# A change to a kernel

A Trainium2 kernel in Tile for eight cores. Each change is traced through the code before it is run; then its result is given, and at the end why.

## The inputs

From the reference program:

~~~python
D_MODEL = 1024
BATCH = 1
SEQ = 512
DEPTH = 2
N_EVEN = (DEPTH + 1) // 2
N_ODD = DEPTH // 2
EPS = 1e-6
S5_WIDTH = D_MODEL // 2
S5_GROUP = 16
S5_GROUPS = S5_WIDTH // S5_GROUP
S5_STATE = 64
DT_MIN = 1e-3
DT_MAX = 1e-1
SWA_HEADS = 8
SWA_HEAD_DIM = 64
SWA_WIDTH = SWA_HEADS * SWA_HEAD_DIM
DILATED_CONFIGS = ((128, 1), (512, 4), (2048, 16))
SWA_BLOCK = 128
ROPE_THETA = 10000.0
EVEN_IN = S5_WIDTH + 3 * SWA_WIDTH
EVEN_MIX = S5_WIDTH + SWA_WIDTH
MLSTM_HEADS = 8
MLSTM_HEAD_DIM = D_MODEL // MLSTM_HEADS
MLSTM_WIDTH = MLSTM_HEADS * MLSTM_HEAD_DIM
MLSTM_CHUNK = 64
CONV_WIDTH = 4
ODD_IN = 4 * MLSTM_WIDTH + 2 * MLSTM_HEADS
MLP_HIDDEN = 4 * D_MODEL
kernel_name = 'hybrid_s5_dilated_swa_mlstm_trunk'
~~~

The reference program's inputs, by name, type and shape, before any split over the cores:

~~~text
x: bfloat16 [1, 512, 1024]
norm_mix_g: bfloat16 [2, 1024]
norm_mlp_g: bfloat16 [2, 1024]
mlp_w1: bfloat16 [2, 1024, 4096]
mlp_w2: bfloat16 [2, 4096, 1024]
ev_w_in: bfloat16 [1, 1024, 2048]
s5_a_re: bfloat16 [1, 32, 64]
s5_a_im: bfloat16 [1, 32, 64]
s5_log_dt: bfloat16 [1, 32]
s5_b_re: bfloat16 [1, 32, 64, 16]
s5_b_im: bfloat16 [1, 32, 64, 16]
s5_c_re: bfloat16 [1, 32, 16, 64]
s5_c_im: bfloat16 [1, 32, 16, 64]
s5_d: bfloat16 [1, 512]
s5_w_glu: bfloat16 [1, 512, 512]
swa_q_g: bfloat16 [1, 64]
swa_k_g: bfloat16 [1, 64]
ev_w_out: bfloat16 [1, 1024, 1024]
od_w_in: bfloat16 [1, 1024, 4112]
od_b_gates: bfloat16 [1, 16]
od_conv_w: bfloat16 [1, 4, 2048]
od_conv_b: bfloat16 [1, 2048]
od_head_g: bfloat16 [1, 1024]
od_w_out: bfloat16 [1, 1024, 1024]
~~~

## The kernel

This version passes the check below.

~~~python
import math
import numpy as np
import ml_dtypes
import concourse.bass as bass
from concourse import mybir
ALL = ("core_a", "core_b", "hbm")
AF = mybir.ActivationFunctionType
OP = mybir.AluOpType
F32 = mybir.dt.float32
BF = mybir.dt.bfloat16
AX = mybir.AxisListType
GROUPS = [list(range(8))]
EPS = 1e-6
TWO_PI = 6.283185
SIN_SET = "silu_and_others"
GELU_SET = "gelu_apprx_tanh_and_others"
XP = ((0, 2), (2, 4), (4, 6), (6, 8))
PIECES = ((0, 3), (3, 5), (5, 7), (7, 8))
NP = len(PIECES)
def input_shard_spec():
    return {
        "mlp_w1": (None, None, ALL),
        "mlp_w2": (None, ALL, None),
        "s5_a_re": (None, ALL, None),
        "s5_a_im": (None, ALL, None),
        "s5_log_dt": (None, ALL),
        "s5_b_re": (None, ALL, None, None),
        "s5_b_im": (None, ALL, None, None),
        "s5_c_re": (None, ALL, None, None),
        "s5_c_im": (None, ALL, None, None),
        "s5_d": (None, ALL),
        "s5_w_glu": (None, None, ALL),
        "od_head_g": (None, ALL),
    }
def _tables():
    ident = np.eye(128)
    p = np.arange(128)[:, None]
    j = np.arange(512)[None, :]
    mult = lambda d: ((d >= 0) & (d <= 128)) * 1.0 + ((d >= 0) & (d % 4 == 0)) * 1.0 + ((d >= 0) & (d % 16 == 0)) * 1.0
    mb = np.where(mult(p - (j - 384)) > 0, 0.0, -1e30)
    f = np.arange(128)[None, :]
    ctr = np.concatenate([mult(128 * (3 - m) + f - p) for m in range(4)], axis=1)
    rot = np.zeros((128, 128))
    for m in range(128):
        if m % 64 < 32:
            rot[m + 32, m] = -1.0
        else:
            rot[m - 32, m] = 1.0
    blk = (np.arange(128)[:, None] // 64 == np.arange(128)[None, :] // 64) / 64.0
    inv = 10000.0 ** (-np.arange(0, 64, 2) / 64.0)
    ang = inv[np.arange(128) % 32][:, None] * np.arange(512)[None, :]
    tb = np.concatenate([ident, rot, blk], axis=1).astype(ml_dtypes.bfloat16)
    tm = np.concatenate([mb, ctr], axis=1).astype(ml_dtypes.bfloat16)
    um = np.where(f < p, 1e30, 0.0)
    idx = np.concatenate([np.arange(9), 8.0 * np.arange(1, 65)])[None, :] * np.ones((128, 1))
    ti = np.concatenate([um, idx], axis=1).astype(np.float32)
    tf = np.concatenate([np.cos(ang), np.sin(ang)], axis=1).astype(np.float32)
    return tb, tm, ti, tf
def kernel(tc, ins, outs):
    nc = tc.nc
    out = outs[0]
    V, S, G, T, SY = nc.vector, nc.scalar, nc.gpsimd, nc.tensor, nc.sync
    tbl_b, tbl_m, tbl_i, tbl_f = _tables()
    tb_d = nc.inline_tensor(tbl_b, name="ktb")
    tm_d = nc.inline_tensor(tbl_m, name="ktm")
    ti_d = nc.inline_tensor(tbl_i, name="kti")
    tf_d = nc.inline_tensor(tbl_f, name="ktf")
    pid = nc.sync.partition_id()
    with tc.sbuf_pool(name="sb", bufs=1) as sb, tc.psum_pool(name="pp", bufs=1) as pp:
        cnt = [0]
        PERS = ("ye",)
        cur = [sb]
        def open_pool(name):
            guard = tc.sbuf_pool(name=name, bufs=1, reuse_waits="tile")
            cur[0] = guard.__enter__()
            return guard
        SHARED = {"xa3": 1, "xa2": 6, "xa1": 1, "snd3": 1, "snd2": 2, "snd1": 1, "rcv3": 1, "rcv2": 2, "rcv1": 1, "xs3": 1, "xs2": 4, "xs1": 1, "xf3": 1, "xf2": 2, "xf1": 1, "yr": 1, "wout": 2, "rl": 2, "h": 4, "tt": 4, "sq": 1, "ln": 1, "r": 4, "xn": 2, "cm": 4, "cmg": 4, "w1_": 1, "w2_": 1}
        def st(shape, dt=F32, nm="t"):
            cnt[0] += 1
            if nm in SHARED:
                return sb.tile(shape, dt, name=f"{nm}{cnt[0]}", tag=nm, bufs=SHARED[nm])
            pool = sb if nm in PERS else cur[0]
            return pool.tile(shape, dt, name=f"{nm}{cnt[0]}")
        def ps(shape=(128, 512), dt=F32, tag="ps", bufs=8):
            cnt[0] += 1
            return pp.tile(list(shape), dt, name=f"ps{cnt[0]}", tag=tag, bufs=bufs)
        ev = open_pool("ev")
        xt = st([128, 4, 1024], BF, "xt")
        tb = sb.tile([128, tbl_b.shape[1]], BF, name="tb")
        for t in range(4):
            SY.dma_start(out=xt[:, t, :], in_=ins["x"][0, t * 128:(t + 1) * 128, :])
            if t == 0:
                SY.dma_start(out=tb[:], in_=tb_d[:, :])
        idt = sb.tile([128, tbl_i.shape[1]], F32, name="idt")
        G.dma_start(out=idt[:], in_=ti_d[:, :])
        prm = st([16, 128], BF, "prm")
        abf = st([128, 2, 2], BF, "abf")
        prm2 = st([29, 128], BF, "prm2")
        flat = lambda n: ins[n][:, :, :].flatten()
        rows = lambda a: a.rearrange("(r p) -> r p", p=128)
        with nc.allow_non_contiguous_dma(reason="small parameter columns"):
            for i, n in enumerate(("s5_a_re", "s5_a_im")):
                S.dma_start(out=abf[:, i, :], in_=flat(n).rearrange("(j p) -> p j", p=128))
        ldt = st([128, 2], BF, "ldt")
        for g in range(2):
            src = ins["s5_log_dt"][0, :].rearrange("(j g) -> g j", g=2)[g:g + 1, :]
            G.dma_start(out=ldt[g * 64:(g + 1) * 64, :], in_=src.broadcast_to([64, 2]))
        G.dma_start(out=prm[0:16, :], in_=rows(ins["norm_mix_g"][:, :].flatten()))
        braw = st([128, 2, 2, 16], BF, "braw")
        craw = st([64, 2, 2, 64], BF, "craw")
        for i, n in enumerate(("re", "im")):
            G.dma_start(out=craw[:, i, 0, :], in_=ins["s5_c_" + n][0, :, :, :].rearrange("g c s -> (g c) s"))
        for i, n in enumerate(("re", "im")):
            G.dma_start(out=braw[:, i], in_=ins["s5_b_" + n][:, :, :, :].flatten().rearrange("(j p c) -> p j c", p=128, c=16))
        G.dma_start(out=prm2[27:28, 0:64], in_=ins["swa_q_g"][0:1, :])
        G.dma_start(out=prm2[27:28, 64:128], in_=ins["swa_k_g"][0:1, :])
        for h in range(2):
            G.dma_start(out=prm2[28:29, h * 64:(h + 1) * 64], in_=ins["s5_d"][0:1, :])
        win = st([128, 8, 256], BF, "win")
        wsrc = ins["ev_w_in"][0, :, :].rearrange("(k p) c -> p k c", p=128)
        for i, b0 in ((2, 0), (3, 1536), (0, 512), (1, 1024)):
            SY.dma_start(out=win[:, :, i * 64:(i + 1) * 64], in_=wsrc[:, :, bass.ds(pid * 64 + b0, 64)])
        SY.dma_start(out=prm2[0:16, :], in_=rows(ins["norm_mlp_g"][:, :].flatten()))
        SY.dma_start(out=prm2[16:17, :], in_=ins["od_head_g"][0:1, :])
        for i in range(2):
            SY.dma_start(out=prm2[17 + 5 * i:21 + 5 * i, :], in_=ins["od_conv_w"][0, :, bass.ds(pid * 128 + 1024 * i, 128)])
            SY.dma_start(out=prm2[21 + 5 * i:22 + 5 * i, :], in_=ins["od_conv_b"][0:1, bass.ds(pid * 128 + 1024 * i, 128)])
        tf = st([128, tbl_f.shape[1]], F32, "tf")
        SY.dma_start(out=tf[:], in_=tf_d[:, :])
        tm = st([128, tbl_m.shape[1]], BF, "tm")
        SY.dma_start(out=tm[:], in_=tm_d[:, :])
        xo = st([64, 1024], BF, "xo")
        SY.dma_start(out=xo[:], in_=ins["x"][0, bass.ds(pid * 64, 64), :])
        ident, rot0, blk64 = tb[:, 0:128], tb[:, 128:256], tb[:, 256:384]
        maskb, ctr = tm[:, 0:512], tm[:, 512:1024].rearrange("p (m f) -> p m f", m=4)
        cosr, sinr = tf[:, 0:512], tf[:, 512:1024]
        um, idx = idt[:, 0:128], idt[:, 128:201]
        DEP = mybir.DependencyInfo(mybir.DependencyClass.Sync, mybir.DependencyReason.DATA)
        chain = []
        def load(o, i, after=None, depth=3):
            d = SY.dma_start(out=o, in_=i)
            if after is not None:
                tc.add_manual_dep(d.ins, after.ins.name, DEP, reason="phase gate")
            if len(chain) >= depth:
                tc.add_manual_dep(d.ins, chain[-depth].ins.name, DEP, reason="few loads in flight")
            chain.append(d)
        def load_wout(w, src, halves, after):
            n = 128 // halves
            for r in range(0, 8, halves):
                for h in range(halves):
                    a = h * 512 + r * n
                    load(w[h * n:(h + 1) * n, r:r + halves, :], src[a:a + n * halves, :].rearrange("(r p) d -> p r d", p=n), after)
        def load_w1(l, after):
            w1 = st([128, 8, 512], BF, "w1_")
            for h in range(4):
                load(w1[:, h * 2:(h + 1) * 2], ins["mlp_w1"][l, h * 256:(h + 1) * 256, :].rearrange("(k p) f -> p k f", p=128), after)
            return w1
        def load_w2(l, after):
            w2 = st([128, 4, 1024], BF, "w2_")
            for h in range(4):
                load(w2[:, h], ins["mlp_w2"][l, h * 128:(h + 1) * 128, :], after)
            return w2
        prT = sb.tile([128, 20], F32, name="prT")
        pr2 = sb.tile([128, 29], F32, name="pr2")
        gbf = sb.tile([128, 4, 8], BF, name="gbf")
        ones = sb.tile([128, 128], BF, name="ones")
        V.memset(ones[:], 1.0)
        onesm = sb.tile([128, 128], BF, name="onesm")
        V.memset(onesm[:], 1.0 / 128.0)
        epsb = sb.tile([128, 1], F32, name="epsb")
        V.memset(epsb[:], EPS)
        lneps = sb.tile([128, 1], F32, name="lneps")
        V.memset(lneps[:], math.log(EPS))
        on32 = sb.tile([128, 128], F32, name="on32")
        V.memset(on32[:], 1.0)
        MAN = {mybir.EngineType.PE, mybir.EngineType.Activation, mybir.EngineType.DVE}
        def coll(o, i, **kw):
            with tc.collective(replica_groups=GROUPS, shared_outs=[o], sems=1) as cc:
                (recv,) = cc.sems
                inc = cc.remote_dma_broadcast_einops(o, i, remote_sem=recv, **kw)
                cc.wait_inc(recv, inc, acquire=[o])
        def fold_gain(E, w, g, a=0, b=8):
            for k in range(a, b):
                E.tensor_scalar(out=w[:, k], in0=w[:, k], scalar1=g[:, k:k + 1], scalar2=None, op0=OP.mult)
        NOSYNC = mybir.DependencyInfo(mybir.DependencyClass.NoSync, mybir.DependencyReason.DATA)
        def table(after, name="natural_log_exp_and_others"):
            t = nc.scalar.preload_act_table_set(name)
            if after is not None:
                tc.add_manual_dep(t.ins, after.ins.name, NOSYNC, reason="table order")
            return t
        sq_box = []
        def rms(xT, power):
            sq = st([128, 8, 64], BF, "sq")
            sq_box.append(sq)
            S.activation(out=sq[:], in_=xT[:], func=AF.Square)
            p = ps((128, 64))
            for k in range(8):
                T.matmul(p[:], ones[:], sq[:, k, :], start=(k == 0), stop=(k == 7))
            ln = st([128, 64], F32, "ln")
            S.activation(out=ln[:], in_=p[:], func=AF.Ln, scale=1.0 / 1024, bias=epsb[:])
            r = st([128, 64], F32, "r")
            S.activation(out=r[:], in_=ln[:], func=AF.Exp, scale=power)
            return r
        def warm(n):
            p = ps()
            for _ in range(n):
                T.matmul(p[:, 0:384], ident, tb[:], start=True, stop=True)
        def bcast(cc, sem, o, i, **kw):
            return cc.remote_dma_broadcast_einops(o, i, remote_sem=sem, **kw)
        def xa_set(pieces):
            return [st([128, 8, b - a, 64], BF, f"xa{b - a}") for a, b in pieces]
        def block(outs_, sems):
            return tc.collective(replica_groups=GROUPS, shared_outs=outs_, sems=sems)
        PAT_X = dict(repeat="R p b f -> S p R b f")
        PAT_Y = dict(rearrange="R p S f -> S p R f")
        def rhs(xa, k, pieces=XP):
            for i, (a, b) in enumerate(pieces):
                if a <= k < b:
                    return xa[i][:, :, k - a, :]
        def v8(p):
            return p.rearrange("p (r f) -> p r f", r=8)
        xbd = st([128, 2, 2, 8, 64], BF, "xbd")
        clb = st([128, 2, 2, 9, 64], BF, "clb")
        V.memset(xbd[:], 0.0)
        V.memset(clb[:], 0.0)
        va = st([128, 4, 128], BF, "va")
        V.memset(va[:, :, 0:64], 1.0)
        wglu = sb.tile([128, 8, 64], BF, name="wglu")
        V.memset(wglu[64:128], 0.0)
        dd = st([128, 64], BF, "dd")
        V.memset(dd[:], 0.0)
        xaT = st([128, 4, 8, 128], BF, "xaT")
        def cmul(E, orr, oi, a_r, a_i, b_r, b_i, shape, neg_im=False):
            t = [st(shape, F32, "cmg" if E is G else "cm") for _ in range(4)]
            E.tensor_mul(t[0][:], a_r, b_r)
            E.tensor_mul(t[1][:], a_i, b_i)
            E.tensor_sub(orr, t[0][:], t[1][:])
            E.tensor_mul(t[2][:], a_r, b_i)
            E.tensor_mul(t[3][:], a_i, b_r)
            if neg_im:
                E.tensor_add(t[2][:], t[2][:], t[3][:])
                E.tensor_scalar(out=oi, in0=t[2][:], scalar1=-1.0, scalar2=0.0, op0=OP.mult, op1=OP.add)
            else:
                E.tensor_add(oi, t[2][:], t[3][:])
        def x_transpose(t):
            p = ps((128, 8, 128), BF)
            for k in range(8):
                T.transpose(p[:, k, :], xt[:, t, k * 128:(k + 1) * 128], ident)
            return p
        def x_evac(t, p):
            V.tensor_copy(out=xaT[:, t], in_=p[:])
        def gram(t):
            for k in range(8):
                T.matmul(gr[:, t, :], xaT[:, t, k, :], xaT[:, t, k, :], start=(k == 0), stop=(k == 7))
        manual = tc.manual_schedule(engines=MAN)
        manual.__enter__()
        table(None)
        pw0 = ps()
        for _ in range(14):
            T.matmul(pw0[:, 0:128], ones[:], ones[:], start=True, stop=True)
        gr = ps((128, 4, 128))
        p0 = x_transpose(0)
        a32 = st([128, 3, 2], F32, "a32")
        V.tensor_copy(out=a32[:, 2, :], in_=ldt[:])
        V.tensor_copy(out=a32[:, 0:2, :], in_=abf[:])
        dt = st([128, 2], F32, "dt")
        S.activation(out=dt[:], in_=a32[:, 2, :], func=AF.Exp)
        gmix = [prT[:, 4:12], prT[:, 12:20]]
        gbf0 = gbf[:, 0, :]
        p1 = x_transpose(1)
        pprm1 = ps((128, 64), BF)
        T.transpose(pprm1[:, 0:16], prm[:], ident[0:16, 0:16])
        p2 = x_transpose(2)
        k0, k1, k2, kr, ki = (st([128, 2], F32, "kk") for _ in range(5))
        x_evac(0, p0)
        ar = st([128, 2], F32, "ar")
        V.tensor_mul(ar[:], a32[:, 0, :], dt[:])
        th = st([128, 2], F32, "th")
        V.scalar_tensor_tensor(out=th[:], in0=a32[:, 1, :], scalar=1.0 / (2 * math.pi), in1=dt[:], op0=OP.mult, op1=OP.mult)
        ex = st([128, 2, 9], F32, "ex")
        for j in range(2):
            S.activation(out=ex[:, j, :], in_=idx[:, 0:9], func=AF.Exp, scale=ar[:, j:j + 1])
        table(None, SIN_SET)
        ph = st([128, 2, 2, 73], F32, "ph")
        for j in range(2):
            V.tensor_scalar(out=ph[:, 0, j, :], in0=idx, scalar1=th[:, j:j + 1], scalar2=None, op0=OP.mult)
        V.tensor_scalar(out=ph[:, 1], in0=ph[:, 0], scalar1=0.25, scalar2=None, op0=OP.add)
        rd = st([128, 2, 2, 73], F32, "rd")
        MAGIC = 12582912.0
        V.tensor_scalar(out=rd[:], in0=ph[:], scalar1=MAGIC, scalar2=MAGIC, op0=OP.add, op1=OP.subtract)
        V.tensor_sub(ph[:], ph[:], rd[:])
        sc = st([128, 2, 2, 73], F32, "sc")
        S.activation(out=sc[:], in_=ph[:], func=AF.Sin, scale=TWO_PI)
        V.tensor_copy(out=prT[:, 4:20], in_=pprm1[:, 0:16])
        V.tensor_copy(out=gbf0, in_=gmix[0])
        x_evac(1, p1)
        p3 = x_transpose(3)
        x_evac(2, p2)
        V.tensor_mul(k0[:], a32[:, 0, :], a32[:, 0, :])
        V.tensor_mul(k1[:], a32[:, 1, :], a32[:, 1, :])
        V.tensor_add(k0[:], k0[:], k1[:])
        V.reciprocal(out=k2[:], in_=k0[:])
        S.activation(out=xaT[:, 3], in_=p3[:], func=AF.Copy)
        G.tensor_copy(out=craw[:, :, 1, :], in_=craw[:, :, 0, :])
        wuv = win[:, :, 128:256]
        for h in range(2):
            G.tensor_tensor(out=wuv[:, 4 * h:4 * h + 4], in0=win[:, 4 * h:4 * h + 4, 128:256], in1=gbf0[:, 4 * h:4 * h + 4].unsqueeze(2).broadcast_to([128, 4, 128]), op=OP.mult)
        gram(0)
        gram(1)
        pc = ps((128, 2, 64), BF)
        for i in range(2):
            T.transpose(pc[:, i, :], craw[:, i].rearrange("p a b -> p (a b)"), ident[0:64, 0:64])
        cc32 = st([128, 2, 2, 16], F32, "cc32")
        for g in range(2):
            S.activation(out=cc32[g * 64:(g + 1) * 64], in_=pc[g * 64:(g + 1) * 64].rearrange("p i (j g c) -> p i j g c", j=2, g=2)[:, :, :, g, :], func=AF.Copy)
        whi = st([128, 8, 128], BF, "whi")
        table(None)
        lp = st([128, 2, 2, 9], F32, "lp")
        V.tensor_mul(lp[:, 0], ex[:], sc[:, 1, :, 0:9])
        V.tensor_mul(lp[:, 1], ex[:], sc[:, 0, :, 0:9])
        gram(2)
        gram(3)
        rho = st([128, 2, 2, 64], F32, "rho")
        rotc, rots = sc[:, 1, :, 9:73], sc[:, 0, :, 9:73]
        lpb = lambda i, a, b: lp[:, i, :, a:b].unsqueeze(3).broadcast_to([128, 2, b - a, 16])
        bbb = lambda i, n: i.unsqueeze(2).broadcast_to([128, 2, n, 16])
        clc = st([128, 2, 2, 9, 16], BF, "clc")
        cmul(G, clc[:, 0], clc[:, 1], lpb(0, 0, 9), lpb(1, 0, 9), bbb(cc32[:, 0], 9), bbb(cc32[:, 1], 9), [128, 2, 9, 16], neg_im=True)
        lr1 = st([128, 2], F32, "lr1")
        V.tensor_scalar(out=lr1[:], in0=lp[:, 0, :, 1], scalar1=-1.0, scalar2=None, op0=OP.add)
        li = lp[:, 1, :, 1]
        k3, k4 = st([128, 2], F32, "k3"), st([128, 2], F32, "k4")
        V.tensor_mul(k1[:], li, a32[:, 1, :])
        V.tensor_mul(k3[:], li, a32[:, 0, :])
        V.tensor_mul(k0[:], lr1[:], a32[:, 0, :])
        V.tensor_mul(k4[:], lr1[:], a32[:, 1, :])
        V.tensor_add(kr[:], k0[:], k1[:])
        V.tensor_sub(ki[:], k3[:], k4[:])
        V.tensor_mul(kr[:], kr[:], k2[:])
        V.tensor_mul(ki[:], ki[:], k2[:])
        gm = cur[0].tile([128, 4, 128], F32, name="gm", tag="f2", bufs=2)
        V.tensor_tensor(out=gm[:], in0=gr[:], in1=ident.unsqueeze(1).broadcast_to([128, 4, 128]), op=OP.mult)
        bb = st([128, 2, 2, 16], F32, "bb")
        bc2 = lambda a: a.unsqueeze(2).broadcast_to([128, 2, 16])
        b32 = st([128, 2, 2, 16], F32, "b32")
        V.tensor_copy(out=b32[:], in_=braw[:])
        cmul(V, bb[:, 0], bb[:, 1], bc2(kr[:]), bc2(ki[:]), b32[:, 0], b32[:, 1], [128, 2, 16])
        for k in (6, 7):
            V.tensor_scalar(out=whi[:, k], in0=win[:, k, 0:128], scalar1=gmix[0][:, k:k + 1], scalar2=None, op0=OP.mult)
        xc = st([128, 2, 2, 8, 16], BF, "xc")
        cmul(V, xc[:, 0], xc[:, 1], lpb(0, 0, 8), lpb(1, 0, 8), bbb(bb[:, 0], 8), bbb(bb[:, 1], 8), [128, 2, 8, 16])
        for g in range(2):
            h = slice(g * 64, (g + 1) * 64)
            for j in range(2):
                c0 = (2 * j + g) * 16
                V.tensor_copy(out=xbd[h, :, j, :, c0:c0 + 16], in_=xc[h, :, j])
                clb_i = G.tensor_copy(out=clb[h, :, j, :, c0:c0 + 16], in_=clc[h, :, j])
        for k in range(5):
            S.activation(out=whi[:, k], in_=win[:, k, 0:128], func=AF.Copy, scale=gmix[0][:, k:k + 1])
        v4 = lambda p: p.rearrange("p (t f) -> p t f", t=4)
        pu = ps()
        for k in range(4):
            m0 = T.matmul(v4(pu[:]), wuv[:, k, :], xaT[:, :, k, :], start=(k == 0), stop=False)
        prb = ps()
        T.matmul(prb[:], on32[:], gm[:].rearrange("p t f -> p (t f)"), start=True, stop=True)
        rb0t = st([128, 512], F32, "rb0t")
        S.activation(out=rb0t[:], in_=prb[:], func=AF.Ln, scale=1.0 / 1024, bias=epsb[:])
        S.activation(out=rb0t[:], in_=rb0t[:], func=AF.Exp, scale=-0.5)
        rb0 = rb0t[:]
        S.activation(out=whi[:, 5], in_=win[:, 5, 0:128], func=AF.Copy, scale=gmix[0][:, 5:6])
        for k in range(4, 8):
            T.matmul(v4(pu[:]), wuv[:, k, :], xaT[:, :, k, :], start=False, stop=(k == 7))
        def make_wlo(E, a, b):
            for k in range(a, b):
                E.scalar_tensor_tensor(out=wlo[:, k], in0=win[:, k, 0:128], scalar=gmix[0][:, k:k + 1], in1=whi[:, k], op0=OP.mult, op1=OP.subtract)
        wst = st([64, 2, 2, 8, 128], BF, "wst")
        uv = st([128, 512], BF, "uv")
        wlo = st([128, 8, 128], BF, "wlo")
        pk = ps()
        pq = ps()
        for k in range(8):
            T.matmul(v4(pq[:]), whi[:, k, :], xaT[:, :, k, :], start=(k == 0), stop=False)
        pws = {}
        V.tensor_mul(uv[:], pu[:], rb0)
        for n, (i, j) in enumerate(((0, 0), (1, 0), (0, 1), (1, 1))):
            pws[i, j] = ps((64, 8, 128), BF)
            for l in range(8):
                T.transpose(pws[i, j][:, l, :], xbd[:, i, j, 7 - l, :], ident)
            if n % 2 == 0:
                V.tensor_copy(out=wst[:, i, j], in_=pws[i, j][:])
            else:
                S.activation(out=wst[:, i, j], in_=pws[i, j][:], func=AF.Copy)
        make_wlo(V, 0, 4)
        wl32 = cur[0].tile([128, 4, 128], F32, name="wl32", tag="f2", bufs=2)
        G.tensor_tensor(out=wl32[:], in0=win[:, 4:8, 0:128], in1=gmix[0][:, 4:8].unsqueeze(2).broadcast_to([128, 4, 128]), op=OP.mult)
        G.tensor_tensor(out=wlo[:, 4:8], in0=wl32[:], in1=whi[:, 4:8], op=OP.subtract)
        load(wglu[0:64], ins["s5_w_glu"][0, :, :].rearrange("(r p) c -> p r c", p=64), m0)
        wout_e = st([128, 8, 1024], BF, "wout")
        load_wout(wout_e, ins["ev_w_out"][0, :, :], 2, m0)
        w1_0 = load_w1(0, m0)
        w2_0 = load_w2(0, m0)
        pprm2 = ps((128, 64), BF)
        T.transpose(pprm2[:, 0:29], prm2[:], ident[0:29, 0:29])
        V.tensor_copy(out=pr2[:], in_=pprm2[:, 0:29])
        gmlp = [pr2[:, 0:8], pr2[:, 8:16]]
        for i in range(2):
            z = G.tensor_copy(out=rho[:, i], in_=ex[:, :, 8:9].broadcast_to([128, 2, 64]))
            tc.add_manual_dep(z.ins, clb_i.ins.name, NOSYNC, reason="after the S5 constants")
        G.memset(rho[:, :, :, 0:1], 0.0)
        V.tensor_scalar(out=dd[0:64, :], in0=ident[0:64, 0:64], scalar1=pr2[0:64, 28:29], scalar2=None, op0=OP.mult)
        g32 = st([128, 1], F32, "g32")
        V.tensor_copy(out=g32[64:128, :], in_=pr2[64:128, 27:28])
        V.tensor_scalar(out=g32[0:64, :], in0=pr2[0:64, 27:28], scalar1=0.125, scalar2=None, op0=OP.mult)
        cosg = cosr
        rotg = st([128, 128], F32, "rotg")
        z = G.tensor_scalar(out=rotg[:], in0=rot0, scalar1=g32[:], scalar2=None, op0=OP.mult)
        rotg_i = G.tensor_scalar(out=cosg, in0=cosr, scalar1=g32[:], scalar2=None, op0=OP.mult)
        tc.add_manual_dep(rotg_i.ins, z.ins.name, NOSYNC, reason="rotation first")
        qT = st([128, 512], F32, "qT")
        kT = st([128, 512], F32, "kT")
        yall = st([128, 8, 512], BF, "wout")
        for t in (qT, kT):
            z = G.memset(t[64:128, :], 0.0)
            tc.add_manual_dep(z.ins, clb_i.ins.name, NOSYNC, reason="after the S5 constants")
        yz = G.memset(yall[64:128], 0.0)
        tc.add_manual_dep(yz.ins, rotg_i.ins.name, NOSYNC, reason="after the rotation weights")
        u3 = uv[:].rearrange("p (c l) -> p c l", l=8)
        pvs = ps((128, 2, 2, 64))
        for i in range(2):
            for j in range(2):
                for l in range(8):
                    T.matmul(pvs[:, i, j, :], wst[:, i, j, l, :], u3[0:64, :, l], start=(l == 0), stop=(l == 7))
        for k in range(8):
            T.matmul(v4(pq[:]), wlo[:, k, :], xaT[:, :, k, :], start=False, stop=(k == 7))
        for lag in range(8):
            o = pk[0:64, lag * 64:(lag + 1) * 64]
            n = 0
            for i in range(2):
                for j in range(2):
                    n += 1
                    T.matmul(o, xbd[:, i, j, lag, :], clb[:, i, j, 0, :], start=(n == 1), stop=(n == 4 and lag > 0))
            if lag == 0:
                T.matmul(o, dd[:], ident[:, 0:64], start=False, stop=True)
        rc = rotc.unsqueeze(1).broadcast_to([128, 2, 2, 64])
        rsn = rots.unsqueeze(1).broadcast_to([128, 2, 2, 64])
        ma, mb_, vm, zz = (st([128, 2, 2, 64], F32, "s5t") for _ in range(4))
        V.tensor_mul(ma[:], pvs[:], rc)
        V.tensor_mul(mb_[:], pvs[:], rsn)
        V.tensor_add(vm[:, 0], ma[:, 0], mb_[:, 1])
        V.tensor_sub(vm[:, 1], ma[:, 1], mb_[:, 0])
        fl = lambda a: a.rearrange("p i j c -> p (i j c)")
        V.tensor_tensor_scan(out=fl(zz[:]), data0=fl(rho[:]), data1=fl(vm[:]), initial=0.0, op0=OP.mult, op1=OP.add)
        qk = st([128, 512], F32, "qk")
        V.tensor_mul(qk[:], pq[:], rb0)
        qsq = st([128, 512], BF, "qsq")
        S.activation(out=qsq[:], in_=qk[:], func=AF.Square)
        kall = st([64, 8, 64], BF, "kall")
        S.activation(out=kall[:], in_=pk[0:64].rearrange("p (l c) -> p l c", l=8), func=AF.Copy)
        na, nb = ma, mb_
        V.tensor_mul(na[:], zz[:], rc)
        V.tensor_mul(nb[:], zz[:], rsn)
        ss = st([128, 2, 2, 64], BF, "ss")
        V.tensor_sub(ss[:, 0], na[:, 0], nb[:, 1])
        V.tensor_add(ss[:, 1], na[:, 1], nb[:, 0])
        pv = ps((128, 4, 128), BF)
        pr = ps()
        T.matmul(pr[:], rotg[:], qk[:], start=True, stop=True)
        pm = ps()
        T.matmul(pm[:], blk64, qsq[:], start=True, stop=True)
        lnq = cur[0].tile([128, 512], F32, name="lnq", tag="f2", bufs=2)
        S.activation(out=lnq[:], in_=pm[:], func=AF.Ln, bias=epsb[:])
        rsq = lnq
        S.activation(out=rsq[:], in_=lnq[:], func=AF.Exp, scale=-0.5)
        for t in range(4):
            T.transpose(pv[:, t, :], uv[:, t * 128:(t + 1) * 128], ident)
        S.activation(out=va[:, :, 64:128], in_=pv[:, :, 64:128], func=AF.Copy)
        t1 = st([128, 512], F32, "t1")
        V.tensor_mul(t1[:], qk[:], cosg)
        py = ps()
        py3 = py[0:64, :].rearrange("p (c l) -> p c l", l=8)
        for lag in range(8):
            T.matmul(py3[:, :, lag:8], kall[:, lag, :], u3[0:64, :, 0:8 - lag], start=(lag == 0), stop=False, skip_group_check=True)
        n = 0
        for l in range(8):
            for i in range(2):
                for j in range(2):
                    n += 1
                    T.matmul(py3[:, 1:64, l], clb[:, i, j, l + 1, :], ss[:, i, j, 0:63], start=False, stop=(n == 32), skip_group_check=True)
        t2 = cur[0].tile([128, 512], F32, name="t2", tag="f2", bufs=2)
        for a in (0, 256):
            c = slice(a, a + 256)
            V.tensor_mul(t2[:, c], pr[:, c], sinr[:, c])
            V.tensor_add(t1[:, c], t1[:, c], t2[:, c])
            V.tensor_mul(qT[0:64, c], t1[0:64, c], rsq[0:64, c])
            V.tensor_mul(kT[0:64, c], t1[64:128, c], rsq[64:128, c])
        ya = st([64, 512], BF, "ya")
        table(None, GELU_SET)
        S.activation(out=ya[:], in_=py[0:64, :], func=AF.Gelu_apprx_tanh)
        table(None)
        negm = st([128, 4], F32, "negm")
        pes, pscs = [], []
        def scores(q):
            kn = (q + 1) * 128
            psc = ps()
            T.matmul(psc[:, 0:kn], qT[:, q * 128:kn], kT[:, 0:kn], start=True, stop=False)
            T.matmul(psc[:, 0:kn], ident, maskb[:, 384 - 128 * q:512], start=False, stop=True)
            V.tensor_reduce(out=negm[:, q:q + 1], in_=psc[:, 0:kn], axis=AX.X, op=OP.max, negate=True)
            pe = st([128, 4, 128], BF, "pe")
            S.activation(out=pe[:, 0:q + 1, :].rearrange("p a b -> p (a b)"), in_=psc[:, 0:kn], func=AF.Exp, bias=negm[:, q:q + 1])
            pes.append(pe)
        pTs = {}
        def turn(q):
            ppt = ps((128, 4, 128), BF)
            for k in range(q + 1):
                T.transpose(ppt[:, k, :], pes[q][:, k, :], ident)
            pTs[q] = cur[0].tile([128, 4, 128], BF, name=f"pT{q}", tag="pT", bufs=3)
            V.tensor_mul(pTs[q][:, 0:q + 1, :], ppt[:, 0:q + 1, :], ctr[:, 3 - q:4, :])
        def weigh(q):
            for k in range(q + 1):
                T.matmul(po[:, q * 128:(q + 1) * 128], va[:, k, :], pTs[q][:, k, :], start=(k == 0), stop=(k == q))
        def glu(a, b):
            for r in range(a, b):
                T.matmul(pz[0:64, :], wglu[:, r, :], yall[:, r, :], start=(r == 0), stop=(r == 7))
        ye = st([128, 512], BF, "ye")
        rcd = cur[0].tile([128, 512], F32, name="rcd", tag="f2", bufs=2)
        def normalize(a, b):
            S.activation(out=rcd[0:64, a:b], in_=po[0:64, a:b], func=AF.Ln)
            S.activation(out=rcd[64:128, a:b], in_=rcd[0:64, a:b], func=AF.Exp, scale=-1.0)
            V.tensor_mul(ye[64:128, a:b], po[64:128, a:b], rcd[64:128, a:b])
        scores(0)
        scores(1)
        yr = st([128, 8, 64], BF, "yr")
        xa1 = xa_set(XP)
        blk_a = block([yall[0:64], yr[:]] + [x[:] for x in xa1], 2 + NP)
        cc = blk_a.__enter__()
        n = bcast(cc, cc.sems[0], yall[0:64], ya[:], repeat="R p f -> S p R f")
        cc.wait_inc(cc.sems[0], n, acquire=[yall[0:64]])
        po = ps()
        scores(2)
        scores(3)
        turn(0)
        turn(1)
        pz = ps()
        glu(0, 4)
        weigh(0)
        weigh(1)
        glu(4, 8)
        normalize(0, 256)
        tz = cur[0].tile([64, 512], F32, name="tz", tag="f2", bufs=2)
        V.tensor_scalar(out=tz[:], in0=pz[0:64, :], scalar1=-43.0, scalar2=None, op0=OP.max)
        turn(2)
        turn(3)
        S.activation(out=tz[:], in_=tz[:], func=AF.Exp, scale=-1.0)
        S.activation(out=tz[:], in_=tz[:], func=AF.Ln, bias=1.0)
        tb16 = cur[0].tile([64, 512], BF, name="tb16", tag="pT", bufs=3)
        S.activation(out=tb16[:], in_=tz[:], func=AF.Exp, scale=-1.0)
        fold_gain(V, w1_0, gmlp[0], 0, 4)
        pt0 = ps((128, 8, 64), BF)
        for k in range(4):
            T.transpose(pt0[:, k, :], xo[:, k * 128:(k + 1) * 128], ident[0:64, 0:64])
        weigh(2)
        weigh(3)
        for k in range(4, 8):
            T.transpose(pt0[:, k, :], xo[:, k * 128:(k + 1) * 128], ident[0:64, 0:64])
        V.tensor_mul(ye[0:64, :], tb16[:], ya[:])
        normalize(256, 512)
        x0T = sb.tile([128, 8, 64], F32, name="x0T")
        warm(9)
        V.tensor_copy(out=x0T[:], in_=pt0[:])
        fold_gain(V, w1_0, gmlp[0], 4, 8)
        manual.__exit__(None, None, None)
        def out_proj(cc, sems, y, yr, w, xT, xa, keep=None):
            n = bcast(cc, sems[0], yr[:], y[:].rearrange("p (s f) -> p s f", s=8), **PAT_Y)
            cc.wait_inc(sems[0], n, acquire=[yr[:]])
            xn = st([128, 8, 64], F32, "xn")
            inc = []
            for i, (a, b) in enumerate(XP):
                p = ps((128, b - a, 64))
                for d in range(a, b):
                    for r in range(8):
                        T.matmul(p[:, d - a, :], w[:, r, d * 128:(d + 1) * 128], yr[:, r, :], start=(r == 0), stop=(r == 7))
                xs = st([128, b - a, 64], BF, f"xs{b - a}")
                V.tensor_add(xs[:], p[:], xT[:, a:b, :])
                if keep is not None:
                    keep.append(xs)
                if i >= 2:
                    cc.wait_inc(sems[i - 1], inc[i - 2], acquire=[xa[i - 2][:]])
                inc.append(bcast(cc, sems[1 + i], xa[i][:], xs[:], **PAT_X))
                V.tensor_add(xn[:, a:b, :], p[:], xT[:, a:b, :])
            for i in (NP - 2, NP - 1):
                cc.wait_inc(sems[1 + i], inc[i], acquire=[xa[i][:]])
            return xn
        def mlp(xa, w1, w2, rcvs, cc, hook, before_last, mid, between, tail):
            sems = cc.sems
            pz = [ps() for _ in range(4)]
            for a, b in XP[:-1]:
                for k in range(a, b):
                    for m in range(4):
                        mm = T.matmul(v8(pz[m][:]), w1[:, k, m * 128:(m + 1) * 128], rhs(xa, k), start=(k == 0), stop=False)
                        if k + m == 0 and hook:
                            hook(mm)
            before_last()
            hs = []
            for m in range(4):
                for k in range(*XP[-1]):
                    T.matmul(v8(pz[m][:]), w1[:, k, m * 128:(m + 1) * 128], rhs(xa, k), start=False, stop=(k == 7))
                rl = st([128, 512], F32, "rl")
                S.activation(out=rl[:], in_=pz[m][:], func=AF.Relu)
                h = st([128, 512], BF, "h")
                V.tensor_mul(h[:], pz[m][:], rl[:])
                hs.append(h)
            def w2_piece(i):
                a, b = PIECES[i]
                snd = st([128, 8, b - a, 64], BF, f"snd{b - a}")
                pb = [ps() for _ in range(a, b)]
                if i == 0:
                    for m in range(4):
                        for d in range(a, b):
                            T.matmul(pb[d - a][:], w2[:, m, d * 128:(d + 1) * 128], hs[m][:], start=(m == 0), stop=(m == 3))
                for d in range(a, b):
                    if i > 0:
                        for m in range(4):
                            T.matmul(pb[d - a][:], w2[:, m, d * 128:(d + 1) * 128], hs[m][:], start=(m == 0), stop=(m == 3))
                    if d in (0, 2, 4, 6, 7):
                        S.activation(out=snd[:, :, d - a, :], in_=v8(pb[d - a][:]), func=AF.Copy)
                    else:
                        V.tensor_copy(out=snd[:, :, d - a, :], in_=v8(pb[d - a][:]))
                    between(d)
                return bcast(cc, sems[i], rcvs[i][:], snd[:], rearrange="R p S b f -> S p R b f")
            n = [w2_piece(0)]
            mid()
            n.append(w2_piece(1))
            for i in range(2, NP):
                cc.wait_inc(sems[i - 2], n[i - 2], acquire=[rcvs[i - 2][:]])
                n.append(w2_piece(i))
            tail(n)
        def rcv_set():
            return [st([128, 8, b - a, 64], BF, f"rcv{b - a}") for a, b in PIECES]
        manual = tc.manual_schedule(engines=MAN)
        manual.__enter__()
        x1T = out_proj(cc, cc.sems[1:2 + NP], ye, yr, wout_e, x0T, xa1)
        blk_a.__exit__(None, None, None)
        ev.__exit__(None, None, None)
        cur[0] = sb
        od = open_pool("od")
        owin = st([128, 8, 4, 128], BF, "owin")
        wg = st([128, 8, 2], BF, "wg")
        bg = st([128, 1], BF, "bg")
        def load_odd(mm):
            osrc = ins["od_w_in"][0, :, :].rearrange("(k p) c -> p k c", p=128)
            with nc.allow_non_contiguous_dma(reason="gate columns"):
                for i in range(2):
                    load(wg[:, :, i:i + 1], osrc[:, :, bass.ds(pid + 4096 + 8 * i, 1)], mm)
                    load(bg[i * 64:(i + 1) * 64, 0:1], ins["od_b_gates"][0:1, bass.ds(pid + 8 * i, 1)].broadcast_to([64, 1]))
            for h in range(2):
                for i in range(4):
                    load(owin[:, h * 4:(h + 1) * 4, i, :], osrc[:, h * 4:(h + 1) * 4, bass.ds(pid * 128 + i * 1024, 128)])
        wgr = st([128, 8, 2, 64], BF, "wgr")
        cdg = st([128, 2, 4, 128], BF, "cdg")
        cb = [pr2[:, 21:22], pr2[:, 26:27]]
        bg32 = st([128, 1], F32, "bg32")
        r1_box = []
        def stat1():
            r1_box.append(rms(x1T, -1.0))
        def odd_constants():
            wgf = st([128, 8, 2], F32, "wgf")
            G.tensor_tensor(out=wgf[:], in0=wg[:], in1=gmix[1].unsqueeze(2).broadcast_to([128, 8, 2]), op=OP.mult)
            G.tensor_copy(out=wgr[:], in_=wgf[:].unsqueeze(3).broadcast_to([128, 8, 2, 64]))
            G.tensor_copy(out=bg32[:], in_=bg[:, 0:1])
            for i in range(2):
                for j in range(4):
                    G.tensor_scalar(out=cdg[:, i, j, :], in0=ident, scalar1=pr2[:, 17 + 5 * i + j:18 + 5 * i + j], scalar2=None, op0=OP.mult)
        xa2 = xa_set(PIECES)
        rbc = st([128, 8, 64], F32, "rbc")
        rcv0 = rcv_set()
        blk_b = block([o[:] for o in rcv0] + [x[:] for x in xa2] + [rbc[:]], 2 * NP + 1)
        cc = blk_b.__enter__()
        x2T = st([128, 8, 64], F32, "xn")
        incx = []
        wg2 = wgr[:].rearrange("p k i c -> p k (i c)")
        ws = [wg2, owin[:, :, 0], owin[:, :, 1], owin[:, :, 2], owin[:, :, 3]]
        pj = []
        def inproj(m, a, b):
            for k in range(a, b):
                mm = T.matmul(v8(pj[m][:]), ws[m][:, k, :], rhs(xa2, k, PIECES), start=(k == 0), stop=(k == 7))
            return mm
        red = {}
        sq2 = st([128, 8, 64], BF, "sq")
        def reduce_mm(rcv, i):
            a, b = PIECES[i]
            red[i] = ps((128, b - a, 64))
            for r in range(8):
                T.matmul(red[i][:], ident, rcv[i][:, r], start=(r == 0), stop=(r == 7))
        def scale_add(i, r1, xT, o):
            a, b = PIECES[i]
            t = st([128, b - a, 64], F32, "tt")
            V.tensor_mul(t[:], red[i][:], r1[:].unsqueeze(1).broadcast_to([128, b - a, 64]))
            V.tensor_add(o[:], t[:], xT[:, a:b, :])
            return t
        def keep_x2(i, t):
            a, b = PIECES[i]
            V.tensor_add(x2T[:, a:b, :], t[:], x1T[:, a:b, :])
            S.activation(out=sq2[:, a:b, :], in_=x2T[:, a:b, :], func=AF.Square)
        nx = []
        def send_x2(i):
            a, b = PIECES[i]
            xs = st([128, b - a, 64], BF, f"xs{b - a}")
            t = scale_add(i, r1_box[0], x1T, xs)
            nx.append(bcast(cc, cc.sems[NP + i], xa2[i][:], xs[:], **PAT_X))
            return t
        def got_x2(i):
            cc.wait_inc(cc.sems[NP + i], nx[i], acquire=[xa2[i][:]])
        ts = []
        def between_0(d):
            if d == 5:
                reduce_mm(rcv0, 0)
            if d == 6:
                ts.append(send_x2(0))
        def rcv_last(rcvs, i, n):
            cc.wait_inc(cc.sems[i], n[i], acquire=[rcvs[i][:]])
        def tail_x2(n):
            pj.extend(ps() for _ in range(3))
            reduce_mm(rcv0, 1)
            ts.append(send_x2(1))
            rcv_last(rcv0, 2, n)
            reduce_mm(rcv0, 2)
            ts.append(send_x2(2))
            for i in range(3):
                keep_x2(i, ts[i])
            got_x2(0)
            inproj(0, 0, 3)
            rcv_last(rcv0, 3, n)
            reduce_mm(rcv0, 3)
            a, b = PIECES[3]
            t = st([128, b - a, 64], F32, "tt")
            V.tensor_mul(t[:], red[3][:], r1_box[0][:].unsqueeze(1).broadcast_to([128, b - a, 64]))
            keep_x2(3, t)
            xs = st([128, b - a, 64], BF, "xs1")
            V.tensor_add(xs[:], t[:], x1T[:, a:b, :])
            nx.append(bcast(cc, cc.sems[NP + 3], xa2[3][:], xs[:], **PAT_X))
            pr2s = ps((128, 64))
            for k in range(8):
                T.matmul(pr2s[:], ones[:], sq2[:, k, :], start=(k == 0), stop=(k == 7))
            inproj(1, 0, 3)
            ln = st([128, 64], F32, "ln")
            S.activation(out=ln[:], in_=pr2s[:], func=AF.Ln, scale=1.0 / 1024, bias=epsb[:])
            r2 = st([128, 64], F32, "r")
            S.activation(out=r2[:], in_=ln[:], func=AF.Exp, scale=-0.5)
            got_x2(1)
            inproj(0, 3, 5)
            got_x2(2)
            inproj(0, 5, 7)
            nr = bcast(cc, cc.sems[2 * NP], rbc[:], r2[:], repeat="R p f -> S p R f")
            got_x2(3)
            inproj(0, 7, 8)
            inproj(1, 3, 8)
            tail_box.append(inproj(2, 0, 8))
            cc.wait_inc(cc.sems[2 * NP], nr, acquire=[rbc[:]])
            pj.extend(ps() for _ in range(2))
            pj.extend(ps() for _ in range(2))
        def fold_owin(a, b):
            for k in range(a, b):
                V.tensor_scalar(out=owin[:, k], in0=owin[:, k], scalar1=gmix[1][:, k:k + 1], scalar2=None, op0=OP.mult)
        def before_last_0():
            stat1()
            odd_constants()
        def mid_0():
            fold_owin(0, 8)
        tail_box = []
        mlp(xa1, w1_0, w2_0, rcv0, cc, load_odd, before_last_0, mid_0, between_0, tail_x2)
        blk_b.__exit__(None, None, None)
        rb2 = rbc[:].rearrange("p r f -> p (r f)")
        mo = tail_box[0]
        wout_o = st([128, 8, 1024], BF, "wout")
        load_wout(wout_o, ins["od_w_out"][0, :, :], 1, mo)
        w1_1 = load_w1(1, mo)
        w2_1 = load_w2(1, mo)
        gt = st([128, 512], F32, "gt")
        V.tensor_mul(gt[:], pj[0][:], rb2)
        fa = st([64, 512], F32, "fa")
        S.activation(out=fa[:], in_=gt[64:128, :], func=AF.Abs, bias=bg32[64:128, :])
        S.activation(out=fa[:], in_=fa[:], func=AF.Exp, scale=-1.0)
        S.activation(out=fa[:], in_=fa[:], func=AF.Ln, bias=1.0)
        fm = st([64, 512], F32, "fm")
        V.tensor_scalar(out=fm[:], in0=gt[64:128, :], scalar1=bg32[64:128, :], scalar2=0.0, op0=OP.add, op1=OP.min)
        qps = []
        def qk_scale(i):
            qp = st([128, 515], BF, "qp")
            V.memset(qp[:, 0:3], 0.0)
            V.tensor_mul(qp[:, 3:515], pj[1 + i][:], rb2)
            qps.append(qp)
        def qk_conv(i):
            p = ps()
            for j in range(4):
                T.matmul(p[:], cdg[:, i, j, :], qps[i][:, j:j + 512], start=(j == 0), stop=(j == 3))
            o = st([128, 512], BF, "qko")
            S.activation(out=o[:], in_=p[:], func=AF.Silu, bias=cb[i])
            return o
        qk_scale(0)
        qk_scale(1)
        table(None, SIN_SET)
        qT_ = qk_conv(0)
        kT_ = qk_conv(1)
        table(None)
        inproj(3, 0, 8)
        qkT = [qT_, kT_]
        Fc = st([64, 512], F32, "Fc")
        V.tensor_tensor_scan(out=Fc[:], data0=fm[:], data1=fa[:], initial=0.0, op0=OP.add, op1=OP.subtract)
        ig = st([64, 512], F32, "ig")
        V.scalar_tensor_tensor(out=ig[:], in0=gt[0:64, :], scalar=bg32[0:64, :], in1=Fc[:], op0=OP.add, op1=OP.subtract)
        Mx = st([128, 512], F32, "Mx")
        V.tensor_tensor_scan(out=Mx[0:64], data0=ig[:], data1=ig[:], initial=0.0, op0=OP.max, op1=OP.max)
        pac = ps((128, 4))
        for s in range(4):
            T.matmul(pac[:, s:s + 1], ig[0:1, s * 128:(s + 1) * 128], on32[0:1, 0:1], start=True, stop=True)
        S.activation(out=Mx[64:128], in_=Mx[0:64], func=AF.Copy)
        vt = st([128, 512], BF, "vt")
        V.tensor_mul(vt[:], pj[3][:], rb2)
        acol = st([128, 4], F32, "acol")
        V.tensor_scalar(out=acol[:], in0=pac[:], scalar1=-0.5 * math.log(128.0), scalar2=None, op0=OP.add)
        Md = st([128, 4, 128], F32, "Md")
        V.tensor_tensor(out=Md[:], in0=Mx[:].rearrange("p (a b) -> p a b", a=4), in1=um.unsqueeze(1).broadcast_to([128, 4, 128]), op=OP.add)
        pss = []
        for s in range(4):
            w = 512 - 128 * s
            pss.append(ps())
            T.matmul(pss[s][:, 0:w], qkT[1][:, s * 128:(s + 1) * 128], qkT[0][:, s * 128:512], start=True, stop=True)
        pv2 = ps((128, 4, 128), BF)
        for t in range(4):
            T.transpose(pv2[:, t, :], vt[:, t * 128:(t + 1) * 128], ident)
        inproj(4, 0, 8)
        v2 = st([128, 4, 128], BF, "v2")
        V.tensor_copy(out=v2[:], in_=pv2[:])
        fmx = st([128, 512], F32, "fmx")
        G.tensor_tensor(out=fmx[0:64], in0=Fc[:], in1=Mx[0:64], op=OP.add)
        G.tensor_copy(out=fmx[64:128], in_=fmx[0:64])
        Dt = [st([128, 512], BF, "Dt") for _ in range(4)]
        for s in range(4):
            if s < 3:
                S.activation(out=Dt[s][:, 128:512 - 128 * s], in_=Mx[:, 128 * (s + 1):512], func=AF.Exp, scale=-1.0, bias=acol[:, s:s + 1])
            S.activation(out=Dt[s][:, 0:128], in_=Md[:, s, :], func=AF.Exp, scale=-1.0, bias=acol[:, s:s + 1])
        pn, pd = ps(), ps()
        pts = []
        for s in range(4):
            w = 512 - 128 * s
            t = st([128, 512], BF, "P")
            V.tensor_mul(t[:, 0:w], pss[s][:, 0:w], Dt[s][:, 0:w])
            pts.append(t)
        em = st([128, 512], F32, "em")
        S.activation(out=em[:], in_=fmx[:], func=AF.Exp, scale=-2.0, bias=lneps[:])
        og = st([128, 512], F32, "og")
        V.tensor_mul(og[:], pj[4][:], rb2)
        V.tensor_scalar(out=og[:], in0=og[:], scalar1=-43.0, scalar2=None, op0=OP.max)
        ddn = st([128, 512], F32, "ddn")
        nsq = st([128, 512], BF, "nsq")
        tot = st([128, 512], F32, "tot")
        pms = ps()
        for s in range(4):
            w = 512 - 128 * s
            T.matmul(pd[:, s * 128:512], ones[:], pts[s][:, 0:w], start=(s == 0), stop=(s == 3), skip_group_check=True)
        for s in range(4):
            w = 512 - 128 * s
            T.matmul(pn[:, s * 128:512], v2[:, s, :], pts[s][:, 0:w], start=(s == 0), stop=(s == 3), skip_group_check=True)
        y2 = st([128, 512], BF, "ye")
        HV = (slice(0, 256), slice(256, 512))
        for c in HV:
            S.activation(out=ddn[:, c], in_=pd[:, c], func=AF.Square, scale=1e-3)
            V.scalar_tensor_tensor(out=ddn[:, c], in0=em[:, c], scalar=2.8e17, in1=ddn[:, c], op0=OP.min, op1=OP.max)
        for c in HV:
            S.activation(out=nsq[:, c], in_=pn[:, c], func=AF.Square)
            T.matmul(pms[:, c], onesm[:], nsq[:, c], start=True, stop=True)
        S.activation(out=og[:], in_=og[:], func=AF.Exp, scale=-1.0)
        S.activation(out=og[:], in_=og[:], func=AF.Ln, bias=1.0)
        for c in HV:
            V.tensor_add(tot[:, c], pms[:, c], ddn[:, c])
            S.activation(out=tot[:, c], in_=tot[:, c], func=AF.Ln)
        for c in HV:
            V.scalar_tensor_tensor(out=og[:, c], in0=tot[:, c], scalar=0.5, in1=og[:, c], op0=OP.mult, op1=OP.add)
            S.activation(out=og[:, c], in_=og[:, c], func=AF.Exp, scale=-1.0)
        for c in HV:
            V.scalar_tensor_tensor(out=y2[:, c], in0=pn[:, c], scalar=pr2[:, 16:17], in1=og[:, c], op0=OP.mult, op1=OP.mult)
        warm(18)
        fold_gain(V, w1_1, gmlp[1])
        od.__exit__(None, None, None)
        cur[0] = sb
        yr2 = st([128, 8, 64], BF, "yr")
        xa3 = xa_set(XP)
        with block([yr2[:]] + [x[:] for x in xa3], 1 + NP) as cc:
            xs3 = []
            x3T = out_proj(cc, cc.sems, y2, yr2, wout_o, x2T, xa3, xs3)
        fin = open_pool("fin")
        xgp = [st([64, 8, (b - a) * 128], BF, "xg")[:] for a, b in PIECES]
        rcv1 = rcv_set()
        blk_d = block([o[:] for o in rcv1] + xgp, 2 * NP)
        cc = blk_d.__enter__()
        r3_box = []
        rc3 = st([64, 1], F32, "rc3")
        x3lo = st([128, 1, 64], BF, "x3lo")
        x3k = st([64, 1, 128], F32, "x3k")
        def stat3():
            r3_box.append(rms(x3T, -1.0))
            p = ps((64, 1))
            for k in range(8):
                T.matmul(p[:], sq_box[-1][:, k, :], ones[:, 0:1], start=(k == 0), stop=(k == 7))
            S.activation(out=rc3[:], in_=p[:], func=AF.Ln, scale=1.0 / 1024, bias=epsb[0:64, :])
            S.activation(out=rc3[:], in_=rc3[:], func=AF.Exp, scale=-1.0)
            V.tensor_sub(x3lo[:], x3T[:, 7:8, :], xs3[3][:, 1:2, :])
        def last_rows():
            p = ps((64, 1, 128))
            T.matmul(p[:, 0, :], xs3[3][:, 1, :], ident, start=True, stop=False)
            T.matmul(p[:, 0, :], x3lo[:, 0, :], ident, start=False, stop=True)
            S.activation(out=x3k[:], in_=p[:], func=AF.Copy)
        sends = []
        def go(i):
            return bcast(cc, cc.sems[NP + i], xgp[i], sends[i][:].rearrange("p a b -> p (a b)"), repeat="R p f -> S p R f")
        def done(i, n):
            cc.wait_inc(cc.sems[NP + i], n, acquire=[xgp[i]])
        xsl = {}
        def rows_sum(i):
            a, b = PIECES[i]
            xsl[i] = st([128, b - a, 64], BF, f"xs{b - a}")
            scale_add(i, r3_box[0], x3T, xsl[i])
        def rows_out(i):
            a, b = PIECES[i]
            p = ps((64, b - a, 128), BF)
            for d in range(b - a):
                T.transpose(p[:, d, :], xsl[i][:, d, :], ident)
            xf = st([64, b - a, 128], BF, f"xf{b - a}")
            c = S.activation(out=xf[:], in_=p[:], func=AF.Copy)
            sends.append(xf)
            copies.append(c)
        no = []
        copies = []
        def between_1(d):
            if d == 5:
                reduce_mm(rcv1, 0)
                rows_sum(0)
            if d == 6:
                last_rows()
                rows_out(0)
            if d == 7:
                no.append(go(0))
        def tail_out(n):
            reduce_mm(rcv1, 1)
            rcv_last(rcv1, 2, n)
            rows_sum(1)
            reduce_mm(rcv1, 2)
            rows_sum(2)
            warm(3)
            rows_out(1)
            no.append(go(1))
            rcv_last(rcv1, 3, n)
            rows_out(2)
            no.append(go(2))
            p = ps((64, 1, 128))
            for d in range(1):
                for r in range(8):
                    T.matmul(p[:, d, :], rcv1[3][:, r, d, :], ident, start=(r == 0), stop=(r == 7))
            xf = st([64, 1, 128], BF, "xf1")
            V.scalar_tensor_tensor(out=xf[:], in0=p[:], scalar=rc3[:], in1=x3k[:], op0=OP.mult, op1=OP.add)
            sends.append(xf)
            done(0, no[0])
            no.append(go(3))
            for i in range(1, NP):
                done(i, no[i])
        mlp(xa3, w1_1, w2_1, rcv1, cc, None, stat3, lambda: None, between_1, tail_out)
        blk_d.__exit__(None, None, None)
        manual.__exit__(None, None, None)
        for i, (a, b) in enumerate(PIECES):
            d = (SY, S)[i % 2].dma_start(out=out[0, :, a * 128:b * 128].rearrange("(r f) d -> f r d", f=64), in_=xgp[i])
            if i == 0:
                tc.add_manual_dep(d.ins, copies[2].ins.name, DEP, reason="behind the last all-gathers")
        fin.__exit__(None, None, None)
~~~

## The check

Each version is built for the chip and then run in the instruction-level simulator with its race detector on. The run must end, and the outputs must be finite and agree with the reference within bounds. A version can fail by a data race, a semaphore race, a deadlock, NaN or inf, wrong values, a read of memory that it has not written, or a refusal by the build. The simulator fills memory that was never written with NaN and refuses most reads of bytes that still belong to an earlier tile. Tile gives a tile its slot at its first write; tiles of one tag take their slots in the order in which the code first writes them, while other ready work may be reordered; a deadlock over slots is found when the kernel is built.

## Change 1, to the kernel above

~~~diff
--- before.py
+++ after.py
@@ -473,7 +473,6 @@
         S.activation(out=rsq[:], in_=lnq[:], func=AF.Exp, scale=-0.5)
         for t in range(4):
             T.transpose(pv[:, t, :], uv[:, t * 128:(t + 1) * 128], ident)
-        S.activation(out=va[:, :, 64:128], in_=pv[:, :, 64:128], func=AF.Copy)
         t1 = st([128, 512], F32, "t1")
         V.tensor_mul(t1[:], qk[:], cosg)
         py = ps()
@@ -523,12 +522,15 @@
                 T.matmul(pz[0:64, :], wglu[:, r, :], yall[:, r, :], start=(r == 0), stop=(r == 7))
         ye = st([128, 512], BF, "ye")
         rcd = cur[0].tile([128, 512], F32, name="rcd", tag="f2", bufs=2)
-        def normalize(a, b):
+        def nln(a, b):
             S.activation(out=rcd[0:64, a:b], in_=po[0:64, a:b], func=AF.Ln)
+        def nexp(a, b):
             S.activation(out=rcd[64:128, a:b], in_=rcd[0:64, a:b], func=AF.Exp, scale=-1.0)
+        def nmul(a, b):
             V.tensor_mul(ye[64:128, a:b], po[64:128, a:b], rcd[64:128, a:b])
         scores(0)
         scores(1)
+        S.activation(out=va[:, :, 64:128], in_=pv[:, :, 64:128], func=AF.Copy)
         yr = st([128, 8, 64], BF, "yr")
         xa1 = xa_set(XP)
         blk_a = block([yall[0:64], yr[:]] + [x[:] for x in xa1], 2 + NP)
@@ -541,19 +543,21 @@
         turn(0)
         turn(1)
         pz = ps()
-        glu(0, 4)
+        glu(0, 8)
         weigh(0)
         weigh(1)
-        glu(4, 8)
-        normalize(0, 256)
         tz = cur[0].tile([64, 512], F32, name="tz", tag="f2", bufs=2)
         V.tensor_scalar(out=tz[:], in0=pz[0:64, :], scalar1=-43.0, scalar2=None, op0=OP.max)
         turn(2)
         turn(3)
         S.activation(out=tz[:], in_=tz[:], func=AF.Exp, scale=-1.0)
+        nln(0, 256)
         S.activation(out=tz[:], in_=tz[:], func=AF.Ln, bias=1.0)
+        nexp(0, 256)
         tb16 = cur[0].tile([64, 512], BF, name="tb16", tag="pT", bufs=3)
         S.activation(out=tb16[:], in_=tz[:], func=AF.Exp, scale=-1.0)
+        nln(256, 512)
+        nexp(256, 512)
         fold_gain(V, w1_0, gmlp[0], 0, 4)
         pt0 = ps((128, 8, 64), BF)
         for k in range(4):
@@ -562,8 +566,9 @@
         weigh(3)
         for k in range(4, 8):
             T.transpose(pt0[:, k, :], xo[:, k * 128:(k + 1) * 128], ident[0:64, 0:64])
+        nmul(0, 256)
         V.tensor_mul(ye[0:64, :], tb16[:], ya[:])
-        normalize(256, 512)
+        nmul(256, 512)
         x0T = sb.tile([128, 8, 64], F32, name="x0T")
         warm(9)
         V.tensor_copy(out=x0T[:], in_=pt0[:])
~~~

### Trace

**Step 1. The hunks.**
- Hunk 1 removes the Activation copy `pv[:, :, 64:128]` to `va[:, :, 64:128]` from its place after the `pv` transposes.
- Hunk 2 splits `normalize` into `nln` (po rows 0-63 to `rcd[0:64]`), `nexp` (to `rcd[64:128]`) and `nmul` (`po[64:128]` times `rcd[64:128]` to `ye[64:128]`), and puts the `va` copy after `scores(1)`.
- Hunk 3 merges `glu(0, 4)` and `glu(4, 8)` into `glu(0, 8)` before `weigh(0)`. It removes `normalize(0, 256)`, then places `nln(0, 256)`, `nexp(0, 256)`, `nln(256, 512)` and `nexp(256, 512)` among the sigmoid activations. Tags touched: `f2` (2 slots), `pT` (3 slots).
- Hunk 4 replaces `normalize(256, 512)` by `nmul(256, 512)` and adds `nmul(0, 256)` before the `ye[0:64, :]` product.

**Step 2. The moved `va` copy: does anyone read `va` before it?** The readers of `va` are the matmuls in `weigh`, `T.matmul(po[...], va[:, k, :], pTs[q][:, k, :], ...)`. The first is `weigh(0)`, after `po = ps()`, which follows the new copy in the code. Columns 0-63 hold ones from the `V.memset`. Both halves are therefore written before the first read.

**Step 3. Does holding `pv` longer starve PSUM?** The tag `ps` has 8 slots of one bank. `pv` is `[128, 4, 128]` BF, 1024 bytes per partition, one bank. Tiles first written after it: `pr`, `pm`, `py`, psc of `scores(0)`, psc of `scores(1)`. That makes six with `pv`. The older ones have readers that stand earlier: `pvs` by `ma`/`mb_`, `pq` by `qk`, `pk` by `kall`. On Activation the copy stands behind the Exp of `scores(1)`, which needs only the sixth of these tiles. The eighth tile after `pv` is the `ppt` of `turn(0)` (psc2, psc3, then `ppt`), and the copy precedes that in code and does not depend on it. No cycle forms.

**Step 4. `glu(0, 8)`.** The loop runs r = 0 with `start=True`, r = 1..6 with neither, r = 7 with `stop=True`, into `pz[0:64, :]`. `pz` and `po` are two live tiles, so they have two banks, and one group's start does not clear the other's bits. `yall[0:64]` was acquired by `cc.wait_inc(cc.sems[0], n, acquire=[yall[0:64]])` and rows 64-127 were zeroed by `G.memset`. Reads by `tz` follow the r = 7 matmul.

**Step 5. Tag `f2`: does the swapped first-write order of `rcd` and `tz` block?** The order of first writes was gm, wl32, lnq, t2, rcd, tz; it becomes gm, wl32, lnq, t2, tz, rcd. `lnq` (alias `rsq`) and `t2` are last read in the `for a in (0, 256)` loop on Vector, ahead of `scores(0)`. So both slots come free before `tz` and `rcd`, and each takes one. Nothing later uses the tag. Closed.

**Step 6. Tag `pT`.** Writes: pT0, pT1, pT2, pT3, tb16. pT3 takes the slot of pT0, whose last reader is `weigh(0)`; tb16 takes the slot of pT1, whose last reader is `weigh(1)`. Both stand before `turn(2)`. The two `weigh` calls now stand after `glu(0, 8)`, which waits on the broadcast of `ya`; that broadcast does not depend on the `weigh` calls, so nothing waits on itself.

**Step 7. First half of the normalization.** `weigh(0)` writes po columns 0-127 with one matmul (k = 0); `weigh(1)` writes 128-255 with k = 0, 1. Then `nln(0, 256)` reads `po[0:64, 0:256]`, all written. `nexp(0, 256)` reads `rcd[0:64, 0:256]`, just written, and `nmul(0, 256)` reads `po[64:128, 0:256]` and `rcd[64:128, 0:256]`. All operands of `nmul` start at partition 64, one tensor from PSUM and one from SBUF, which is within the Trainium skill's limit of one PSUM input for a Vector instruction. Sound.

**Step 8. Second half: who writes `po[0:64, 256:512]` before `nln(256, 512)`?** The code order after the change is: `tb16` Exp, `nln(256, 512)`, `nexp(256, 512)`, `fold_gain(V, w1_0, gmlp[0], 0, 4)`, `pt0 = ps(...)`, four transposes, `weigh(2)`, `weigh(3)`. Columns 256-383 are written only by `weigh(2)` (k = 0..2) and columns 384-511 only by `weigh(3)` (k = 0..3). Both stand after the read. Before the change `normalize(256, 512)` stood behind them.

Could the scheduler repair the order? Tile tracks dependencies in the order in which the instructions are traced. The Ln is traced first, so `weigh(2)` becomes a write after a read and must wait for the Ln. Inside `manual_schedule` the queues keep the code's order as well. The Ln therefore reads before the write on every schedule.

Could an earlier write cover these columns? `po` is a fresh tile, first written by `weigh(0)` at columns 0-127. A matmul with start clears status bits over the bank but no data, as the Trainium skill's PSUM page states. Columns 256-511 of the bank hold what an earlier tile left there, since all eight banks have been used by earlier `ps` tiles.

**Step 9. What follows.** `nln(256, 512)` reads 256 columns that `po` never wrote, and the check refuses bytes that still belong to an earlier tile. If the read were let through, `rcd[:, 256:512]` would hold logs of foreign numbers and `nmul(256, 512)` would scale the attention output of tokens 256-511 by them. The read itself comes before any such value.

**Step 10. Remaining places.** `nmul(256, 512)` stands after `weigh(3)`, so its `po` operand is good; only its `rcd` operand is spoiled. `ye[0:64]` and `ye[64:128]` are all written before `out_proj` broadcasts `y`. No semaphore count changes.

**Step 11. Weighing.** One fault is found, certain on every schedule: the Ln of `po[0:64, 256:512]` runs ahead of `weigh(2)` and `weigh(3)`. Wrong values or NaN would come only downstream of it. The forecast is a refused read of PSUM bytes not yet written by this tile.

Verdict before the run: it reads memory that it has not written, or goes out of bounds (chance of passing: 3 in 100).

### Result

The version read memory that it had not written, or went out of bounds.

~~~text
concourse.bass_interp.WorkerFailure: Worker process crashed during simulation: 1 (exit code 1), 2 (exit code 1), 3 (exit code 1), 4 (exit code 1), 5 (exit code 1), 6 (exit code 1), 7 (exit code 1), 8 (exit code 1)
Worker 1 raised RuntimeError: Attempt to read data for psum tensor ps108_683 (id: 25) accessed memory that's potentially conflicting with
- ps18_192 (line 86, id: 2)
(The other workers' errors are in this exception's `raised`, and on stderr.)
~~~

## Trying a fix

Step 8 found this fault. ps108_683 (id 25) is `po`, the 25th PSUM tile; ps18_192 (id 2, line 86) is `gr`, an earlier holder of its bank. The repair must put `nln(256, 512)` and `nexp(256, 512)` behind `weigh(3)`; the rest of the split stays.

~~~diff
--- before.py
+++ after.py
@@ -557,6 +557,4 @@
         tb16 = cur[0].tile([64, 512], BF, name="tb16", tag="pT", bufs=3)
         S.activation(out=tb16[:], in_=tz[:], func=AF.Exp, scale=-1.0)
-        nln(256, 512)
-        nexp(256, 512)
         fold_gain(V, w1_0, gmlp[0], 0, 4)
         pt0 = ps((128, 8, 64), BF)
@@ -569,4 +567,6 @@
         nmul(0, 256)
         V.tensor_mul(ye[0:64, :], tb16[:], ya[:])
+        nln(256, 512)
+        nexp(256, 512)
         nmul(256, 512)
         x0T = sb.tile([128, 8, 64], F32, name="x0T")
~~~

The second Ln now follows both matmul groups that fill `po` columns 256 to 511, so each byte it reads belongs to `po`, and `nmul(256, 512)` gets fresh factors. No tile or semaphore count is added, and `rcd` is still first written by `nln(0, 256)` after `tz`. Its slot is held slightly longer, but no later tile uses `f2`. The remaining risk is a second fault hidden in the moved `va` copy or the merged `glu`; the trace found none. Chance of passing: 94 in 100.

The patched version passed the check.

The run confirms the moved lines: the second Ln and Exp now stand behind `weigh(3)`, though nothing was run on a chip. This cures the fault with no extra order; it gives up hoisting the second half, while the first half's Ln and Exp stay among the sigmoid activations. Directly behind `weigh(3)` would serve too. The moved `va` copy and merged `glu` were not tested alone.

## Why change 1 failed

The rule that decides the case is the check's: most reads of a tile's bytes are allowed only after that tile's own write. Before the change, `normalize(256, 512)` behind `weigh(3)` kept it. On a chip (not run) the Ln would take stale data: the Trainium skill's PSUM page says `first_mm` clears bits, not data. Half the attention output would then be wrong or NaN.

The trace in hindsight. The forecast was right, and by the true cause. Step 8 decided it, by listing the writers of `po` columns 256-511 and their place after the Ln; step 7 rightly cleared the first half.

Step 3 is false: "Tiles first written after it: `pr`, `pm`, `py`". The `pr` and `pm` matmuls precede the `pv` transposes. After `pv` come `py`, two psc, two more psc, two `ppt`, `pz`. So "The eighth tile after `pv` is the `ppt` of `turn(0)`" should name `pz`, and the psc of `scores(1)` is fourth counting `pv`, not "the sixth". No cycle forms either way, and the patched version, which keeps the moved `va` copy, was built and passed.

Step 9 is false in a detail: only `rcd[0:64, 256:512]` would hold logs, while `nmul(256, 512)` multiplies by `rcd[64:128, 256:512]`, the Exp of the negated logs.

To carry over. When a helper is split and its pieces are hoisted among other activations, recheck for each piece's column range that the matmuls writing exactly those PSUM columns stand earlier in the code. One half being ready says nothing about the other.
